# A change to a kernel

A Trainium2 kernel in raw Bass. Each change is traced through the code before it is run; then its result is given, and at the end why.

## The inputs

From the reference program:

~~~python
D_MODEL = 1024
BATCH = 1
SEQ = 256
DEPTH = 2
N_META = 16
EPS = 1e-6
GATE_CLAMP = 1.0 - 1e-6
CONV_DIM = D_MODEL // 2
CONV_K = 31
MLA_HEADS = D_MODEL // 128
Q_RANK = D_MODEL // 4
KV_RANK = D_MODEL // 8
NOPE_DIM = 64
ROPE_DIM = 32
V_DIM = 64
QK_DIM = NOPE_DIM + ROPE_DIM
ROPE_BASE = 10000.0
Q_BLOCK = 128
HGRN_HEADS = D_MODEL // 256
HGRN_DK = 128
HGRN_DV = (D_MODEL // 2) // HGRN_HEADS
HGRN_CHUNK = 64
D_FF = 4 * D_MODEL
N_BRANCH = 3
SPLIT_SIZES = (
    2 * CONV_DIM,
    Q_RANK,
    KV_RANK,
    ROPE_DIM,
    HGRN_HEADS * HGRN_DK,
    HGRN_HEADS * HGRN_DK,
    HGRN_HEADS * HGRN_DV,
    HGRN_HEADS * HGRN_DV,
    N_BRANCH * D_MODEL,
)
SPLIT_POINTS = tuple(int(s) for s in np.cumsum(SPLIT_SIZES)[:-1])
N_IN = int(sum(SPLIT_SIZES))
DEEPNORM_ALPHA = (2.0 * DEPTH) ** 0.25
DEEPNORM_BETA = (8.0 * DEPTH) ** -0.25
LN_EPS = 1e-5
N_ATTN_HEADS = 8
REL_BUCKETS = 32
REL_MAX_DIST = 2048
A_HEADS = 8
A_HEAD_DIM = D_MODEL // 16
A_BLOCK = 128
def setup_inputs(seed=0):
    out = dict(first_inputs(seed))
    for name, value in second_inputs(seed + 1).items():
        if name != "x":
            out[name + "_2"] = value
    return out
def setup_inputs(seed=0):
    import zlib
    import numpy as np
    out = dict(_drawn_inputs(seed))
    spreads = {}
    factors = {'conv_ln_b': 4.386,
     'q_a_norm_g': 3.512,
     'q_norm_g': 3.492,
     'k_norm_g': 3.84,
     'rel_bias_2': 4.632,
     'ab_conv_2': 2.825,
     'ab_head_norm_2': 34.105,
     'c_gate_b_2': 8.0,
     'c_cmp_pos_2': 4.663,
     'moe_br_g_2': 7.07,
     'moe_br_e_2': 26.068}
    for name, (base, spread) in spreads.items():
        noise = np.random.default_rng([zlib.crc32(name.encode()), seed]).standard_normal(out[name].shape)
        drawn = base * np.exp(spread * noise) if base else spread * noise
        out[name] = jnp.asarray(drawn.astype(out[name].dtype))
    for name, factor in factors.items():
        out[name] = (out[name] * factor).astype(out[name].dtype)
    return out
~~~

## The kernel

This version passes the check below. Parts that the changes do not touch are left out, as marked.

~~~python
from contextlib import ExitStack
import numpy as np
import concourse.bass as bass
from concourse import mybir
F32 = mybir.dt.float32
F32R = mybir.dt.float32r
I32 = mybir.dt.int32
ALU = mybir.AluOpType
ACT = mybir.ActivationFunctionType
AX = mybir.AxisListType
D = 1024
KT = D // 128
# ... lines 13 to 195 left out
class Splits:
    def __init__(self):
        self.chunks, self.marks, self.known = [], {}, ()
        self.first, self.routed = {}, {}
        self.slot, self.turn, self.before, self.last = [], [], [], {}
        self.by_pool = []
# ... lines 202 to 208 left out
        before = self.last.get(slot)
# ... lines 210 to 213 left out
    def limit(self, mark):
        begun, n = self.marks[mark]
        count = min(begun - 1 + SPLIT, len(self.chunks))
        while count and self.chunks[count - 1] > n - 2 + RING and self.before[self.chunks[count - 1]] not in self.known:
            count -= 1
        return count
class Follower:
    def __init__(self, splits, split):
        self.splits, self.split, self.next, self.paused = splits, split, 0, False
        self.ceilings = [splits.first["moe", l, "gate", 0, 0] for l in range(2)] + [len(splits.chunks)]
# ... lines 224 to 226 left out
    def one(self):
        self.split(self.next, self.splits.chunks[self.next])
# ... lines 229 to 240 left out
    def take(self, pe, key, bank=None):
# ... lines 242 to 247 left out
        assert key not in self.of, key
# ... lines 249 to 265 left out
def build_program(nc, stream, params, consts, x_in, out, scratch):
    n_chunks = stream.shape[0] // 128
    with ExitStack() as ctx:
# ... lines 269 to 298 left out
        with ExitStack() as parts:
            XK_HI, XK_LO = (sb(f"XK_{p}", 2, D, dtype=F32R, stack=parts) for p in ("HI", "LO"))
            sb("unused_rows", 2 * KT * T - 4 * D, stack=parts)
            X_HI, X_LO = (sb(f"X_{p}", KT, 256, dtype=F32R, stack=parts) for p in ("HI", "LO"))
# ... lines 303 to 328 left out
        hidden_parts += [tuple(t[:, e, :].rearrange("p (j n) -> p j n", j=4) for t in (XK_HI, XK_LO)) for e in range(2)] + [(HL_HI, HL_LO)]
# ... lines 330 to 406 left out
            return cst("ones", 0, m, k)
        ident = lambda k: cst("ident", 0, k, k)
        HT = XT[:, :, N_META:T]
        LOGITS = SQ[:20, 2048:2304]
        banks = Banks(psum, [sem(f"bank_full{b}") for b in range(8)], [sem(f"bank_free{b}") for b in range(8)])
        arrived = [sem(f"weights_arrived{s}") for s in range(ROUTED_RING)]
        w_used, split_hi, split_lo, split_pool, split_used = (sem(n) for n in ("weights_used", "split_hi", "split_lo", "split_pool", "split_used"))
        splits = Splits()
        def ring_slot(n):
            s = splits.slot[n]
            return ring[:, s, :] if s < RING else SQ[:, CHUNK * (s - RING) : CHUNK * (s - RING) + CHUNK]
        block = ctx.enter_context(nc.Block())
        SCHEDULE = schedule()
        @block.tensor
        def _(pe):
            state = {"n": 0, "held": None, "release": []}
            keys = {}
            def filled(done):
                splits.marks[keys.pop(done.name)] = (len(splits.chunks), state["n"])
            def mm(dst, w, x, start=True, stop=True, done=None):
                if isinstance(w, tuple):
                    mm(dst, w[0], x[0], start, False)
                    mm(dst, w[0], x[1], False, False)
                    mm(dst, w[1], x[0], False, stop, done)
                    return
                ins = nc.tensor.matmul(dst, w, x, start=start, stop=stop, skip_group_check=True)
                if done is not None:
                    ins.then_inc(done, 1)
                    filled(done)
                elif state["release"]:
                    ins.then_inc(state["release"].pop(0), 1)
            def turn(dst, src, k, done=None):
                ins = nc.tensor.transpose(dst, src, ident(k))
                if done is not None:
                    ins.then_inc(done, 1)
                    filled(done)
            def columns(w, lo, n):
                return tuple(p[:, lo : lo + n] for p in w) if isinstance(w, tuple) else w[:, lo : lo + n]
            def chunk(split=False, routed=None, by_pool=False):
                n = state["n"]
                splits.place(routed)
                state["n"] += 1
                state["release"] += [state["held"]] if state["held"] is not None else []
                state["held"] = split_used if split else w_used
                if split:
                    i = len(splits.chunks)
                    splits.chunks.append(n)
                    splits.by_pool.append(by_pool)
                    pe.wait_ge(split_pool if by_pool else split_lo, splits.by_pool.count(by_pool))
                    return W_HI[:, i % SPLIT, :], W_LO[:, i % SPLIT, :]
                pe.wait_ge(arrived[splits.slot[n]], 16 * splits.turn[n])
                return ring_slot(n)
            def take(*key, bank=None):
                dst = banks.take(pe, key, bank)
                keys[banks.filled(key).name] = key
                return dst, banks.filled(key)
            def project(key, x, n=T, chunks=1, ready=None, by_pool=False):
                dst, done = take(*key)
                for c in range(chunks):
                    w = chunk(isinstance(x(0), tuple), by_pool=by_pool)
                    for k in range(KT):
                        last = c == chunks - 1 and k == KT - 1
# ... lines 469 to 478 stand in the diff
                            last = c == 3 and k == 1
                            mm(dsts[i][0][:n, :], x(2 * c + k, lo, n), columns(w, 512 * k, 512),
                               c + k == 0, last, dsts[i][1] if last else None)
            def half_projects(key, x, n, parts=range(4), ready=None):
                for c in parts:
                    w = chunk(isinstance(x(0), tuple))
                    for j in range(2):
                        dst, done = take(*key, 2 * c + j)
                        for k in range(4):
                            if ready is not None and (c, j) == (parts[0], 0):
                                ready(k)
                            mm(dst[:, :n], columns(w, 512 * j + 128 * k, 128), x(k), k == 0, k == 3, done if k == 3 else None)
            def column_sums(key, x, kt, n, ready=None):
                dst, done = take(*key)
                for k in range(kt):
                    if ready is not None:
                        ready(k)
                    mm(dst[:, :n], ones(128, 128), x(k), k == 0, k == kt - 1, done if k == kt - 1 else None)
            sq = lambda k, n=T: SQ[:, n * k : n * k + n]
            hn = lambda k: HN[:, k, :]
            hn_parts = lambda k: (HN_HI[:, k, :], HN_LO[k])
            def start():
                dst, done = take("bucket_bias")
                mm(dst[:HEADS, :384], PAR[:BUCKETS, PARAMS["rel"][0] : PARAMS["rel"][0] + HEADS], cst("bucket", rows=BUCKETS), done=done)
                for l in range(DEPTH):
                    dst, done = take("router_offset", l)
                    mm(dst[:, :20], ones(1, 128), par(f"rbias{l}", 1), True, False)
                    for k in range(KT):
                        shift = par(f"lnb0_{l}")[:, k : k + 1].to_broadcast([128, 128])
                        mm(dst[:, :20], shift, par(f"router{l}")[:, 20 * k : 20 * k + 20], False, k == 7, done if k == 7 else None)
            def till(name, before):
                return lambda k: pe.wait_ge(sem(name), before + k + 1)
            def bias():
                pe.wait_ge(sem("hankel"), 16)
                for g in range(4):
                    dst, done = take("bias", g)
                    mm(dst[:, :], cst("flip"), SQ[:, 512 * g : 512 * g + 512], done=done)
            def norm(r):
                if r == 0:
                    pe.wait_ge(sem("loaded"), 32)
                column_sums(("norm", r), sq, KT, T, till("norm_squares", KT * r))
            def conv_in(l):
                banks.hold(("conv_sum", l), 7)
                project(("conv_a", l, 0), hn, ready=till("normed", KT * 2 * l))
                project(("conv_g", l, 0), hn)
                for j in range(1, 4):
                    project(("conv_a", l, j), hn_parts, ready=till("hn_split", KT * l) if j == 1 else None, by_pool=True)
                    project(("conv_g", l, j), hn_parts, by_pool=True)
            def hgrn_in(l):
                for name in ("hf", "hq", "hg", "hi"):
                    for j in range(4):
                        project((name, l, j), hn_parts, by_pool=True)
            def hgrn_rows(l):
                for j in range(4):
                    banks.await_read(pe, ("hi", l, j))
                for i, (lo, n) in enumerate(TOK1):
                    dst, done = take("hi_rows", l, i)
                    for j in range(4):
                        turn(dst[:n, 128 * j : 128 * j + 128], HB[:, j, lo : lo + n], 128, done if j == 3 else None)
            def mla_in(l):
                for j in range(2):
                    project(("cq", l, j), hn_parts, by_pool=True)
                project(("ckv", l), hn_parts, by_pool=True)
                project(("rope", l), hn_parts, by_pool=True)
# ... lines 543 to 548 left out
            def gate(l, b, m):
                at = first_column(l)
                if b == 0:
                    project(("gate", l, b, m), lambda k: (HN_HI[:, k, at:], HN_LO[k][:, at:]), T - at, by_pool=True)
                else:
                    project(("gate", l, b, m), lambda k: HN[:, k, at:], T - at)
# ... lines 555 to 605 left out
            def mla_q(l):
                pe.wait_ge(sem("latents"), 2 * l + 1)
                for g in range(2):
                    w = chunk()
# ... lines 610 to 613 left out
            def mla_kv(l):
                pe.wait_ge(sem("latents"), 2 * l + 2)
                w = chunk()
                for h in range(HEADS):
                    dst, done = take("k", l, h)
                    mm(dst[:NOPE, :T], w[:, 64 * h : 64 * h + 64], CKV[:, :], done=done)
                for i, (lo, n) in enumerate(TOK1):
                    dst, done = take("v", l, i)
                    mm(dst[:n, :], CKV[:, lo : lo + n], w[:, 512:1024], done=done)
            def head_sums(l, which, lo):
                if lo == 0:
                    pe.wait_ge(sem("head_squares"), 2 * l + which + 1)
                row_sums(("head_var", l, which), lambda h: SQ[:QK, T * h : T * h + T], QK, HEADS, lo, lo + 4)
            def key_spread(l, lo):
                if lo == 0:
                    pe.wait_ge(sem("row_roots"), 3 * l + 2)
                for h in range(lo, lo + 4):
                    spread(("head_root", l, h), h, QK, HEADS, MU)
            def query_roots(l):
                pe.wait_ge(sem("row_roots"), 3 * l + 3)
                dst, done = take("query_roots", l)
                for i, (lo, n) in enumerate(TOK1):
                    turn(dst[:n, HEADS * i : HEADS * i + HEADS], HR[:HEADS, lo : lo + n], HEADS, done if i == 2 else None)
            def att_scores(l, h):
                banks.await_read(pe, ("head_root", l, h))
                for i, (lo, n) in enumerate(TOK1):
                    dst, done = take("att", l, h, i)
                    mm(dst[:n, : lo + n], QH[:QK, h, lo : lo + n], KH[:QK, h, : lo + n], done=done)
            def att_turn(l, h):
                pe.wait_ge(sem("att_probs"), HEADS * l + h + 1)
                dst, done = take("att_turned", l, h)
                base = (0, T, T + T - 128)
                for i, (lo, n) in enumerate(TOK1):
                    for s in range(i + 1):
                        k = TOK1[s][1]
                        turn(dst[:k, base[s] + lo - 128 * s : base[s] + lo - 128 * s + n], P2[h % 3][:n, i, 128 * s : 128 * s + k], n,
                             done if (i, s) == (2, 2) else None)
            def att_values(l, p):
                dst, done = take("pv", l, p)
                for h in (2 * p, 2 * p + 1):
                    banks.await_read(pe, ("att_turned", l, h))
                    row = dst[64 * (h % 2) : 64 * (h % 2) + 64, :]
                    for s, (lo, k) in enumerate(TOK1):
                        b = (0, T, T + T - 128)[s]
                        mm(row[:, lo:T], MV[:k, s, 64 * h : 64 * h + 64], PT2[h % 2][:k, b : b + T - lo], s == 0, s == 2,
                           done if (h % 2, s) == (1, 2) else None)
            def mix_out(l):
                at = first_column(l)
                for m in range(KT):
                    project(("mix_out", l, m), (lambda k: (FN_HI[l][:, k, :], FN_LO[l][:, k, :])) if m else (lambda k: MIX[:, k, at:]), T - at,
                            ready=(till("mixed", KT * l), till("mix_split", KT * l))[m] if m < 2 else None)
            def ff1(l, half):
                at = first_column(l)
                for m in range(FH * half, FH * half + FH):
                    project(("ff1", l, m), (lambda k: (FN_HI[l][:, k, :], FN_LO[l][:, k, :])) if m > 1 else (lambda k: HN[:, k, at:]), T - at,
                            ready=(till("normed", KT * (2 * l + 1)), None, till("norm_split", KT * l))[m] if m < 3 else None)
            def ff2(l, half):
                at = first_column(l)
                for m in range(KT):
                    project(("ff2", l, half, m), lambda k: (F1_HI[l][:, k, :], F1_LO[l][:, k, :]), T - at, chunks=2,
                            ready=None if m else till("hidden_split", FT * l + FH * half))
            ht = lambda k: HT[:, k, :]
            x_parts = lambda k: (X_HI[:, k, :], X_LO[:, k, :])
            x_tok = lambda k, lo, n: (X_HI[:, k, lo : lo + n], X_LO[:, k, lo : lo + n])
            ht_tok = lambda k, lo, n: HT[:, k, lo : lo + n]
            TOK2 = [(0, 128), (128, 128)]
# ... lines 680 to 694 stand in the diff
                    dst, done = take("if", g)
                    for k in range(KT):
                        mm(dst[:4, :256], PAR[:, at + 8 * k + 4 * g : at + 8 * k + 4 * g + 4], ht(k), k == 0, k == 7, done if k == 7 else None)
            def gate_rows():
                pe.wait_ge(sem("gate_rows"), 1)
                dst, done = take("gate_cols")
                for i in range(2):
                    for a in range(2):
                        turn(dst[:, 8 * i + 4 * a : 8 * i + 4 * a + 4], ROWS[:4, 1 + a, 128 * i : 128 * i + 128], 4,
                             done if (i, a) == (1, 1) else None)
            def a_scores(h):
                if h == 0:
                    banks.await_read(pe, ("aq", 3))
                    banks.await_read(pe, ("ak", 3))
                rows = slice(64 * (h % 2), 64 * (h % 2) + 64)
                for i in range(2):
                    dst, done = take("a", h, i)
                    mm(dst[:, : 128 * i + 128], AQ[rows, h // 2, 128 * i : 128 * i + 128], AK[rows, h // 2, : 128 * i + 128], done=done)
            def turn_probs(key, ready, count, p):
                pe.wait_ge(sem(ready), count)
                dst, done = take(*key)
                for i, s, b in ((0, 0, 0), (1, 0, 128), (1, 1, 256)):
                    turn(dst[:, b : b + 128], p[:, i, 128 * s : 128 * s + 128], 128, done if s else None)
            def a_turn(h):
                turn_probs(("a_turned", h), "a_probs", h + 1, P[h % 2])
            def a_values(p):
                dst, done = take("a_pv", p)
                for h in (2 * p, 2 * p + 1):
                    banks.await_read(pe, ("a_turned", h))
                    row = dst[64 * (h % 2) : 64 * (h % 2) + 64, :]
                    mm(row[:, 0:256], AV[:, 0, 64 * h : 64 * h + 64], PT[h % 2][:, 0:256], True, False)
                    mm(row[:, 128:256], AV[:, 1, 64 * h : 64 * h + 64], PT[h % 2][:, 256:384], False, True, done if h % 2 else None)
            def b_scores(h):
                if h == 0:
                    pe.wait_ge(sem("bqk_ready"), 1)
                for i in range(2):
                    dst, done = take("b_row", h, i)
                    mm(dst[:, :256], ident(4)[:, h : h + 1].to_broadcast([4, 128]), ROWS[:4, 0, :], done=done)
                    dst, done = take("b", h, i)
                    mm(dst[:, : 128 * i + 128], BC[:, h, 128 * i : 128 * i + 128], BC[:, 4 + h, : 128 * i + 128], done=done)
            def b_turn(h):
                turn_probs(("b_turned", h), "b_weights", h + 1, P[2 + h % 2])
            def b_values(h):
                banks.await_read(pe, ("b_turned", h))
                dst, done = take("b_pv", h)
                mm(dst[:, 0:256], BV[:, 0, 128 * h : 128 * h + 128], PT[2 + h % 2][:, 0:256], True, False)
                mm(dst[:, 128:256], BV[:, 1, 128 * h : 128 * h + 128], PT[2 + h % 2][:, 256:384], False, True, done)
            def b_mean(g):
                for h in (2 * g, 2 * g + 1):
                    banks.await_read(pe, ("b_pv", h))
                dst, done = take("b_mean", g)
                mm(dst[:, :], ones(128, 128), YAB[:, 4 + 2 * g : 6 + 2 * g, :], done=done)
            def b_var(g):
                pe.wait_ge(sem("b_squares"), g + 1)
                dst, done = take("b_var", g)
                mm(dst[:, :], ones(128, 128), SQ[:, 512 * g : 512 * g + 512], done=done)
            def y_out(l):
                def ready(k):
                    if l:
                        banks.await_read(pe, ("c_pv", k))
                    elif k < 4:
                        banks.await_read(pe, ("a_pv", k))
                    else:
                        pe.wait_ge(sem("y_ready"), k - 3)
                for m in range(KT):
                    project(("y_out", l, m), x_parts if m or l else lambda k: YAB[:, k, :], 256,
# ... lines 761 to 763 left out
            def mean_part(r, k):
# ... lines 765 to 768 left out
                mm(dst[:, :256], ones(128, 128), ht(k), k == 0, k == KT - 1, done if k == KT - 1 else None)
# ... lines 770 to 775 left out
            def router_rows(l):
                pe.wait_ge(sem("router_scaled"), l + 1)
                dst, done = take("router_rows", l, bank=2)
                for k in range(KT):
                    if k == KT - 1:
                        mm(dst[:20, :256], par(f"router{l}")[:, 20 * k : 20 * k + 20], ht(k), False, True, done)
                    else:
                        w = par(f"router{l}")[:, 20 * k : 20 * k + 20]
                        ins = nc.tensor.matmul(dst[:20, :256], w, ht(k), start=k == 0, stop=False, skip_group_check=True)
                        ins.then_inc(sem("router_read"), 1)
                pe.wait_ge(sem("before"), l + 1)
# ... lines 787 to 793 left out
            def token_rows(l, i):
                for h in range(2):
                    dst, done = take("x_tok", l, i, h, bank=4 + 2 * i + h)
# ... lines 797 to 806 left out
            def expert_chunk(l, part, e, c):
                splits.first["moe", l, part, e, c] = splits.first["moe", l, "last"] = len(splits.chunks)
                at = EXPERT_CHUNKS * (e % GROUP) + 4 * ("gate", "up", "down").index(part)
                return chunk(True, (l, e // GROUP, at + c))
# ... lines 811 to 823 left out
            def gather(l, k):
                if k == 0:
                    pe.wait_ge(sem("slots_chosen"), l + 1)
                    for i in range(2):
                        for h in range(2):
                            banks.await_read(pe, ("x_tok", l, i, h))
# ... lines 830 to 844 left out
            def wide(l, part, e, c):
# ... lines 846 to 848 left out
                for k in range(2):
                    if (part, e) == ("gate", 0):
                        pe.wait_ge(sem("x_split"), KT * (2 * l + 2) + 2 * c + k + 1)
                    for j in range(4):
                        dst, done = outs[j // 2]
                        last = c == 3 and k == 1
                        mm(dst[:, 256 * (j % 2) : 256 * (j % 2) + 256], columns(w, 512 * k + 128 * j, 128), x_parts(2 * c + k),
# ... lines 856 to 899 left out
            def moe_lead(l):
                splits.marks["moe", l, "start"] = (len(splits.chunks), state["n"])
# ... lines 902 to 914 left out
            def c_in():
                for j in range(4):
                    project(("c_src", j), x_parts if j else ht, 256, ready=(till("ln_done", KT), till("x_split", 3 * KT))[j] if j < 2 else None)
                for j in range(8):
                    project(("c_q", j), x_parts, 256)
                for j in range(4):
                    project(("c_k", j), x_parts, 256)
                tokens(("c_v",), x_tok, TOK2)
                at = PARAMS["wcg"][0]
                for i in range(2):
                    dst, done = take("c_gate", i)
                    mm(dst[:, :24], ones(1, 128), par("cgbias", 1), True, False)
                    for k in range(KT):
                        mm(dst[:, :24], ht_tok(k, 128 * i, 128), PAR[:, at + 24 * k : at + 24 * k + 24], False, k == 7, done if k == 7 else None)
            def compress(s, c):
# ... lines 930 to 933 left out
                w = chunk()
# ... lines 935 to 942 left out
            def c_blocks(s):
                w = chunk()
# ... lines 945 to 996 left out
            for name, *args in SCHEDULE:
                if name in steps:
                    steps[name](*args)
                splits.marks["step", name, *args] = (len(splits.chunks), state["n"])
            splits.known = frozenset(splits.chunks)
# ... lines 1002 to 1009 left out
        def _(act):
# ... lines 1011 to 1023 left out
            def wait_bank(*key):
                return banks.await_(act, key)
# ... lines 1026 to 1130 left out
                fn_free(HAT[:, :n, :, SB * i : SB * i + SB], src, ACT.Copy, ("turned", l, i))
            def hgrn_values(l):
                for h in range(4):
                    evacuate(("ho", l, h), HO[:, h, :T])
                fn(SQ[:, : 4 * T].rearrange("p (h t) -> p h t", h=4), HO[:, :, :T], ACT.Square, sem("hgrn_squares"))
                ready_root()
            def hgrn_norm(l):
                root(("hgrn_var", l), HR[:4, :], T, 128, 4)
            def mla_norm(l):
                root(("cq_var", l), RS[:, :T], T, 256)
                root(("ckv_var", l), MU[:, :T], T, 128)
            def mla_q(l):
                for h in range(HEADS):
                    evacuate(("q", l, h), QH[:QK, h, :], rows=QK)
            def mla_kv(l):
                for h in range(HEADS):
                    evacuate(("k", l, h), KH[:NOPE, h, :], rows=NOPE)
                for i, (_, n) in enumerate(TOK1):
                    evacuate(("v", l, i), MV[:n, i, :], 512, rows=n)
            def head_squares(l, which):
                src = (QH, KH)[which][:QK, :, :].rearrange("p h t -> p (h t)")
                if which:
                    wait_bank("head_var", l, 0)
                fn(SQ[:QK, : HEADS * T], src, ACT.Square, sem("head_squares"))
            def key_rows(l):
                fn(KH[NOPE:QK, :, :], bc(KR[NOPE:QK, None, :], [ROPE, HEADS, T]), ACT.Copy)
            def turned_key_rows(l):
                act.wait_ge(sem("key_turned"), l + 1)
                fn(KH[NOPE:QK, :, :], bc(MU[NOPE:QK, None, :T], [ROPE, HEADS, T]), ACT.Copy, sem("keys_turned"))
            def head_roots(l):
                ready_root()
                wait_bank("hgrn_root", l, 3)
                root(("head_var", l, 0), HR[:HEADS, :], T, QK, HEADS)
                root(("head_var", l, 1), MU[:HEADS, :T], T, QK, HEADS)
            def att_scores(l, h):
                act.wait_ge(sem("att_max"), HEADS * l + h + 1)
                s = 16 * (h % 3)
                for i, (lo, n) in enumerate(TOK1):
                    p = P2[h % 3][:n, i, : lo + n]
                    fn(p, p, ACT.Exp, sem("att_exps"), scale=QUERY_SCALE[:n, i, h : h + 1], bias=SM[:n, s + 4 + i : s + 5 + i], accum_out=SM[:n, s + 8 + i : s + 9 + i])
            def att_turn(l, h):
                src = wait_bank("att_turned", l, h)
                if h >= 2:
                    wait_bank("pv", l, h // 2 - 1)
                n = T + T - 128
                fn(PT2[h % 2][:, :n], src[:, :n], ACT.Copy)
                fn_free(PT2[h % 2][:16, n : n + 16], src[:16, n : n + 16], ACT.Copy, ("att_turned", l, h))
            def att_values(l, p):
                evacuate(("pv", l, p), OT[:, p, :])
            def ff1(l, half):
                for m in range(FH * half, FH * half + FH):
                    if FT * l + m >= 4:
                        act.wait_ge(sem("hidden_split"), FT * l + m - 3)
                    at = first_column(l)
                    evacuate(("ff1", l, m), F1[l][:, m % 4, :], T - at, ACT.Relu)
            def ff2(l, half):
                for m in range(KT):
                    wait_bank("ff2", l, half, m)
                    follow(("ff2", l, half, m))
            def ab_in():
                for j in range(4):
                    evacuate(("aq", j), AQ[:, j, :], 256, scale=A_SCALE)
                for j in range(4):
                    evacuate(("ak", j), AK[:, j, :], 256)
                for i in range(2):
                    evacuate(("av", i), AV[:, i, :], 512)
            def bqk_in(j):
                evacuate(("bqk", j), BIN[:, j, 3:259], 256)
            def bv_in():
                for i in range(2):
                    evacuate(("bv", i), BV[:, i, :], 512)
            def bo_in(j):
                evacuate(("bo", j), SBO[:, j, :], 256)
            def y_chunks():
                follow.paused = False
                follow.to(splits.marks["step", "y_out", 0][0] - (KT - 1) + 2)
            def bo_gates():
                fn(SBO[:, :, :], SBO[:, :, :], ACT.Sigmoid, sem("bo_gates"))
            def b_gates():
                act.wait_ge(sem("forget_abs"), 1)
                fn(ROWS[:4, 5, :], ROWS[:4, 5, :], ACT.Exp, scale=-1.0)
                fn(ROWS[:4, 5, :], ROWS[:4, 5, :], ACT.Ln, sem("forget_logs"), bias=1.0)
            def gate_rows():
                banks.await_read(act, ("gate_cols",))
                floors = COLS[:, :].rearrange("p (i c) -> p i c", i=2)[:, :, 4:8]
                fn(floors, floors, ACT.Exp, sem("floors"))
            def b_conv():
                act.wait_ge(sem("b_convolved"), 1)
                fn(BC[:, :, :], BC[:, :, :], ACT.Silu, sem("b_silu"))
            def a_scores(h):
                act.wait_ge(sem("a_max"), h + 1)
                s = 32 + 16 * (h % 2)
                for i in range(2):
                    p = P[h % 2][:, i, : 128 * i + 128]
                    fn(p, p, ACT.Exp, sem("a_exps"), bias=SM[:, s + 4 + i : s + 5 + i], accum_out=SM[:, s + 8 + i : s + 9 + i])
            def turned(key, dst, before):
                src = wait_bank(*key)
                if before is not None:
                    wait_bank(*before)
                fn_free(dst[:, :384], src[:, :384], ACT.Copy, key)
            def a_turn(h):
                turned(("a_turned", h), PT[h % 2], ("a_pv", h // 2 - 1) if h >= 2 else None)
            def a_values(p):
                evacuate(("a_pv", p), YAB[:, p, :], 256)
            def b_scores(h):
                if h == 0:
                    follow.paused = True
                    act.wait_ge(sem("floors"), 1)
                for i in range(2):
                    act.wait_ge(sem("b_masked"), 2 * h + i + 1)
                    p = P[2 + h % 2][:, i, : 128 * i + 128]
                    fn(p, p, ACT.Exp, sem("b_exps"), bias=COLS[:, 8 * i + h : 8 * i + h + 1])
            def b_turn(h):
                turned(("b_turned", h), PT[2 + h % 2], ("b_pv", h - 2) if h >= 2 else None)
            def b_values(h):
                evacuate(("b_pv", h), YAB[:, 4 + h, :], 256)
            def b_mean(g):
                act.wait_ge(sem("b_centered"), g + 1)
                fn(SQ[:, 512 * g : 512 * g + 512], YAB[:, 4 + 2 * g : 6 + 2 * g, :].rearrange("p h t -> p (h t)"), ACT.Square, sem("b_squares"))
                if g == 0:
                    ready_root()
            def b_root(g):
                root(("b_var", g), AQ[:, 2 * g : 2 * g + 2, :].rearrange("p h t -> p (h t)"), 512, 128, eps=1)
            def layer_norm(r):
                ready_root()
                for k in range(KT):
                    act.wait_ge(sem("ln_centered"), KT * r + k + 1)
                    fn(SQ[:, 256 * k : 256 * k + 256], HT[:, k, :], ACT.Square, sem("ln_squares"))
                root(("ln_var", r), RS[:, :256], 256, D, eps=1)
                l, j = r // 2, r % 2
                if j == 0:
                    evacuate(("iota", l), IOTA[:, :], 128)
                for k in range(KT):
                    act.wait_ge(sem("ln_scaled"), KT * r + k + 1)
# ... lines 1265 to 1268 left out
            def x_high(tiles):
                for k in tiles:
                    fn(X_HI[:, k, :], HT[:, k, :], ACT.Copy, sem("x_hi"))
            def x_tok_high(l, i):
                for h in range(2):
                    fn(XK_HI[:, i, 512 * h : 512 * h + 512], wait_bank("x_tok", l, i, h), ACT.Copy, sem("x_tok_hi"))
# ... lines 1275 to 1332 left out
            def c_in():
# ... lines 1334 to 1339 left out
                follow(("c_v", "chunks"))
# ... lines 1341 to 1392 left out
        def _(dve):
            lane = Lane(dve, sem("vector_step"))
            def split(s, n):
                if splits.by_pool[s]:
# ... lines 1397 to 1409 left out
            def wait_bank(*key):
                return banks.await_(dve, key)
# ... lines 1412 to 1680 left out
            def b_taps(j):
# ... lines 1682 to 1684 left out
                banks.await_read(dve, ("bqk", j))
# ... lines 1686 to 1694 left out
            def masked_max(key, p, src, bias_, acc, first=None):
                if first is not None:
                    wait_bank(*first)
                lane(nc.vector.tensor_tensor_reduce(p, src, bias_, 1.0, NEG, ALU.add, ALU.max, acc))
            def a_scores(h):
                s = 32 + 16 * (h % 2)
                for i in range(2):
                    src = wait_bank("a", h, i)
                    if i == 0 and h >= 2:
                        wait_bank("a_turned", h - 2)
                    ins = nc.vector.tensor_tensor_reduce(P[h % 2][:, i, : 128 * i + 128], src[:, : 128 * i + 128], BIAS_A[:, h, 128 - 128 * i :],
                                                         1.0, NEG, ALU.add, ALU.max, SM[:, s + i : s + i + 1])
                    free(ins, "a", h, i)
                ts(SM[:, s + 4 : s + 6], SM[:, s : s + 2], -1.0, None, ALU.mult, done=sem("a_max"))
            def a_norm(h):
                s = 32 + 16 * (h % 2)
                dve.wait_ge(sem("a_exps"), 2 * (h + 1))
                lane(nc.vector.reciprocal(SM[:, s + 12 : s + 14], SM[:, s + 8 : s + 10]))
                for i in range(2):
                    p = P[h % 2][:, i, : 128 * i + 128]
                    ts(p, p, SM[:, s + 12 + i : s + 13 + i], None, ALU.mult, done=sem("a_probs") if i else None)
            def b_scores(h):
                if h == 0:
                    follow.paused = True
                for i in range(2):
                    src = wait_bank("b_row", h, i)
                    if i == 0 and h >= 2:
                        wait_bank("b_turned", h - 2)
                    n = 128 * i + 128
                    tt(P[2 + h % 2][:, i, :n], src[:, :n], cst("causal", 256 - 128 * i, n), ALU.add, sem("b_masked"))
                    free(nc.vector.memset(SM[:, 31:32], 0.0), "b_row", h, i)
            def b_norm_weights(h):
                s = 144
                for i in range(2):
                    p = P[2 + h % 2][:, i, : 128 * i + 128]
                    dve.wait_ge(sem("b_exps"), 2 * h + i + 1)
                    src = wait_bank("b", h, i)
                    free(nc.vector.tensor_tensor_reduce(p, src[:, : 128 * i + 128], p, 1.0, 0.0, ALU.mult, ALU.add, SM[:, s + i : s + i + 1]), "b", h, i)
                stt(SM[:, s : s + 2], SM[:, s : s + 2], -1.0, SM[:, s : s + 2], ALU.mult, ALU.max)
                floors = COLS[:, :].rearrange("p (i c) -> p i c", i=2)[:, :, 4 + h]
                tt(SM[:, s : s + 2], SM[:, s : s + 2], floors, ALU.max)
                lane(nc.vector.reciprocal(SM[:, s : s + 2], SM[:, s : s + 2]))
                for i in range(2):
                    p = P[2 + h % 2][:, i, : 128 * i + 128]
                    ts(p, p, SM[:, s + i : s + i + 1], None, ALU.mult, done=sem("b_weights") if i else None)
            def y_chunks():
                follow.paused = False
                follow.to(splits.marks["step", "y_out", 0][0] - (KT - 1) + 2)
            def b_mean(g):
                pair = slice(2 * g, 2 * g + 2)
                y = YAB[:, 4 + 2 * g : 6 + 2 * g, :]
                mean(("b_mean", g), AQ[:, pair, :].rearrange("p h t -> p (h t)"), 512, 128)
                tt(y, y, AQ[:, pair, :], ALU.subtract, sem("b_centered"))
            def b_recip(g):
                reciprocal_root(("b_var", g), AQ[:, 2 * g : 2 * g + 2, :])
            def b_scale(g):
                y = YAB[:, 4 + 2 * g : 6 + 2 * g, :]
                tt(y, y, AQ[:, 2 * g : 2 * g + 2, :], ALU.mult)
                if g == 0:
                    dve.wait_ge(sem("bo_gates"), 1)
                for h in (2 * g, 2 * g + 1):
                    stt(YAB[:, 4 + h, :], YAB[:, 4 + h, :], par("abhead")[:, h : h + 1], SBO[:, h, :], ALU.mult, ALU.mult, sem("y_ready"))
# ... lines 1757 to 1763 stand in the diff
            def c_split(h):
                dve.wait_ge(sem("c_high"), h + 1)
                src = wait_bank("c_pv", h)
                free(nc.vector.tensor_tensor(X_LO[:, h, :], src[:, :256], X_HI[:, h, :].bitcast(F32), ALU.subtract), "c_pv", h)
            def y_out(l):
                for m in range(KT):
                    src = wait_bank("y_out", l, m)
                    free(nc.vector.scalar_tensor_tensor(HT[:, m, :], HT[:, m, :], ALPHA, src[:, :256], ALU.mult, ALU.add), "y_out", l, m)
            def layer_norm(r):
                mean(("ln_mean", r), MU[:, :256], 256, D)
                for k in range(KT):
                    tt(HT[:, k, :], HT[:, k, :], MU[:, :256], ALU.subtract, sem("ln_centered"))
                if r % 2:
                    reciprocal_root(("ln_var", r), RS[:, :256])
                    ln_scale(r, range(KT))
                    return
                l = r // 2
                ts(BEF[:, :], cst("causal", 256, 128), 0.0, None, ALU.is_lt, done=sem("before"))
                ts(MS[:, 20:24], cst("rank"), -float(GROUP_ROWS), 4.0 * GROUP_ROWS, ALU.mult, ALU.add)
                reciprocal_root(("ln_var", r), RS[:, :256])
                ln_scale(r, range(2))
                src = wait_bank("router_rows", l)
                ins = nc.vector.tensor_tensor(LOGITS[:, :], src[:20, :256], RS[:20, :256], ALU.mult)
                lane(ins, sem("logits"))
                free(nc.vector.memset(SM[:, 31:32], 0.0), "router_rows", l)
                ln_scale(r, range(2, 4))
            def ln_scale(r, tiles):
                for k in tiles:
                    if r % 2 == 0 and k < KT - 1:
                        dve.wait_ge(sem("router_read"), (KT - 1) * (r // 2) + k + 1)
                    tt(HT[:, k, :], HT[:, k, :], RS[:, :256], ALU.mult, sem("ln_scaled"))
            def first_of(dst, x, top, scratch_, done=None):
                s4 = [128, 2, 4]
                tt(scratch_, x, bc(top, s4), ALU.is_equal)
                tt(scratch_, scratch_, bc(cst("rank")[:, None, :], s4), ALU.mult)
                lane(nc.vector.tensor_reduce(RT[:, 48:50], scratch_, AX.X, ALU.max))
                tt(dst, scratch_, bc(RT[:, 48:50, None], s4), ALU.is_equal, done)
            pair = lambda a, n=4: RT[:, a : a + 2 * n].rearrange("p (i j) -> p i j", i=2)
            def router(l):
                for i in range(2):
                    src = wait_bank("router", l, i)
                    free(nc.vector.tensor_tensor(RT[:, 20 * i : 20 * i + 20], src[:, :20], RC[:, 20 * l : 20 * l + 20], ALU.add), "router", l, i)
                logits = RT[:, 0:40].rearrange("p (i c) -> p i c", i=2)
                lane(nc.vector.tensor_reduce(RT[:, 40:42], logits[:, :, 0:4], AX.X, ALU.max))
                ts(RT[:, 42:44], RT[:, 40:42], -1.0, None, ALU.mult, done=sem("group_max"))
                group = MS[:, 32:40].rearrange("p (i j) -> p i j", i=2)
                first_of(group, logits[:, :, 0:4], RT[:, 40:42, None], pair(72), sem("group_chosen"))
                ln_scale(2 * l, range(4, 6))
            def order(l):
                src = wait_bank("counts", l)
                free(nc.vector.tensor_copy(MS[:, 48:64], src[:, 0:16]), "counts", l)
                tt(MS[:, 0:4], MS[:, 48:52], MS[:, 52:56], ALU.add)
                largest, shape = MS[:, 12:16], [128, 4]
                lane(nc.vector.tensor_reduce(MS[:, 4:5], MS[:, 0:4], AX.X, ALU.max))
                tt(MS[:, 8:12], MS[:, 0:4], bc(MS[:, 4:5], shape), ALU.is_equal)
                tt(MS[:, 8:12], MS[:, 8:12], cst("rank"), ALU.mult)
                lane(nc.vector.tensor_reduce(MS[:, 4:5], MS[:, 8:12], AX.X, ALU.max))
                tt(largest, MS[:, 8:12], bc(MS[:, 4:5], shape), ALU.is_equal)
                tt(MS[:, 24:28], MS[:, 20:24], largest, ALU.mult)
                tt(MS[:, 28:32], MS[:, 20:24], MS[:, 24:28], ALU.subtract)
                lane(nc.vector.tensor_reduce(MS[:, 28:29], MS[:, 24:28], AX.X, ALU.add))
# ... lines 1825 to 1841 left out
            def x_low(l, tiles):
                for k in tiles:
                    dve.wait_ge(sem("x_hi"), KT * l + k + 1)
                    tt(X_LO[:, k, :], HT[:, k, :], X_HI[:, k, :].bitcast(F32), ALU.subtract, sem("x_split"))
            def x_tok_low(l, i):
                for h in range(2):
                    dve.wait_ge(sem("x_tok_hi"), 4 * l + 2 * i + h + 1)
                    at = slice(512 * h, 512 * h + 512)
                    src = wait_bank("x_tok", l, i, h)
                    free(nc.vector.tensor_tensor(XK_LO[:, i, at], src[:, :], XK_HI[:, i, at].bitcast(F32), ALU.subtract), "x_tok", l, i, h)
# ... lines 1852 to 1905 left out
            def split_x(r, tiles=range(KT)):
                for k in tiles:
# ... lines 1908 to 2032 left out
        def _(pool):
            lane = Lane(pool, sem("gpsimd_step"))
            def split(s, n):
                if not splits.by_pool[s]:
# ... lines 2037 to 2073 left out
        def _(sp):
# ... lines 2075 to 2079 left out
            maker = {n: split_pool if by_pool else split_lo for n, by_pool in zip(splits.chunks, splits.by_pool)}
# ... lines 2081 to 2184 left out
def kernel(**inputs):
# ... lines 2186 to 2188 left out
    tokens = np.concatenate([i["meta"], i["x"][0]], axis=0)
    arrays = {
# ... lines 2191 to 2193 left out
        "x": np.ascontiguousarray(tokens.T.reshape(KT, 128, T).transpose(1, 0, 2)),
# ... lines 2195 to 2203 left out
~~~

## The check

Each version is built for the chip and then run in the instruction-level simulator with its race detector on. The run must end, and the outputs must be finite and agree with the reference within bounds. A version can fail by a data race, a semaphore race, a deadlock, NaN or inf, wrong values, a read of memory that it has not written, or a refusal by the build. The simulator fills memory that was never written with NaN and refuses most reads of bytes that still belong to an earlier tile. The race detector takes semaphore waits and drains, with what follows from them, as order. Queue order serves between TensorE's matmuls and transposes, except in the row-tile case below; on another engine it does not order a compute instruction's write after an earlier compute instruction's read, whatever the distance. It also counts as data races, when nothing orders them, two engines on one PSUM bank and 32-partition quadrant, reads included; two matmuls from different row tiles of one tiling mode into one bank and quadrant; and two Pool instructions in which different Q7 cores both read or both write the same 16 partitions, the cores being counted from each operand's start partition. A wait on an engine's compute instruction covers its earlier compute instructions. Most reads of SBUF or PSUM bytes last written under another tensor's name are refused, padding included.

## Change 1, to the kernel above

~~~diff
--- before.py
+++ after.py
@@ -469,10 +469,10 @@
                         if ready is not None:
                             ready(8 * c + k)
                         mm(dst[:, :n], columns(w, 128 * k, 128), x(8 * c + k), c + k == 0, last, done if last else None)
-            def tokens(key, x, tiles):
+            def tokens(key, x, tiles, by_pool=False):
                 dsts = [take(*key, i) for i in range(len(tiles))]
                 for c in range(4):
-                    w = chunk(isinstance(x(0, 0, 128), tuple))
+                    w = chunk(isinstance(x(0, 0, 128), tuple), by_pool=by_pool)
                     splits.marks[(*key, "chunks")] = (len(splits.chunks), state["n"])
                     for i, (lo, n) in enumerate(tiles):
                         for k in range(2):
@@ -680,15 +680,15 @@
             def ab_in():
                 for i, name in enumerate(("aq", "ak")):
                     for j in range(4):
-                        project((name, j), x_parts if i + j else ht, 256,
+                        project((name, j), x_parts if i + j else ht, 256, by_pool=True,
                                 ready=(lambda k: banks.await_read(pe, ("ff2", DEPTH - 1, 1, k)), till("x_split", 0))[j] if i == 0 and j < 2 else None)
-                tokens(("av",), ht_tok, TOK2)
+                tokens(("av",), x_tok, TOK2, by_pool=True)
             def bqk_in(j):
-                project(("bqk", j), ht, 256)
+                project(("bqk", j), x_parts, 256, by_pool=True)
             def bo_in(j):
                 project(("bo", j), ht, 256)
             def bv_in():
-                tokens(("bv",), ht_tok, TOK2)
+                tokens(("bv",), x_tok, TOK2, by_pool=True)
             def if_in():
                 at = PARAMS["wif"][0]
                 for g in range(2):
@@ -1757,7 +1757,8 @@
                 for h in (2 * g, 2 * g + 1):
                     split_y(4 + h)
             def split_a():
-                wait_bank("ak", 3)
+                for i in range(2):
+                    wait_bank("bv", i)
                 for p in range(4):
                     banks.await_read(dve, ("a_pv", p))
                     split_y(p)
~~~

### Trace

1. The diff, hunk by hunk.
- `tokens` gains `by_pool=False` and hands it to `chunk`. It selects `split_pool` or `split_lo` and touches W_HI, W_LO and the ring.
- `ab_in`: `aq` and `ak` pass `by_pool=True`. `av` moves from `ht_tok` to `x_tok`, split by Pool.
- `bqk_in`: `ht` becomes `x_parts`, split by Pool. `bo_in` stays on `ht`.
- `bv_in`: `ht_tok` becomes `x_tok`, split by Pool.
- `split_a` on VectorE: `wait_bank("ak", 3)` becomes waits on `("bv", 0)` and `("bv", 1)`, before X_HI and X_LO tiles 0..3 take the parts of YAB.

2. The new parameter. The call is `chunk(isinstance(x(0, 0, 128), tuple), by_pool=by_pool)`, and `chunk` is declared `chunk(split=False, routed=None, by_pool=False)`. `x_tok(0, 0, 128)` returns a tuple, so `split` is True. The other tuple user, `tokens(("c_v",), x_tok, TOK2)`, keeps the default and stays on `split_lo`. For `aq` tile 0 the lambda is `ht`, `x(0)` is no tuple, and `chunk(False, by_pool=True)` never reaches `splits.by_pool.append`. It waits on `arrived` as before. No count is shifted by an unsplit chunk.

3. Operand shapes. In `tokens`, `x(2 * c + k, lo, n)` gives two [128, 128] F32R slices and `columns(w, 512 * k, 512)` gives two 512-column slices. `mm` expands them to hi·hi with `start`, hi·lo with start False, and lo·hi with `stop` and `done`. At c=0, k=0 the first product alone starts the group; at c=3, k=1 only the third carries `done`. The output is 512 fp32, one bank, as the Trainium skill's PSUM page allows. `("bv", 0)` and `("bv", 1)` are separate takes, open together as before. `bqk` runs 8 tiles by 3 products into 256 columns. The operand kind is that of `c_v` and `c_q`.

4. Are X_HI and X_LO filled before `av`, `bqk` and `bv` read them? In `ab_in`, i=0, j=1 uses `till("x_split", 0)`: k=0 waits for 1, k=4 for 5, k=7 for 8. TensorE therefore passes `x_split` >= 8 before `aq` 2. `av` follows `ak` in the same function. `bqk_in` and `bv_in` are placed by `schedule()`, whose text is left out. Both use the same layout as `aq`, and results after `ab_in` need no further wait. That they stand after `ab_in` is an assumption, supported by the order of the functions and of the ScalarE handlers.

5. The wait counts for Pool chunks. `chunk` appends first, then waits `splits.by_pool.count(by_pool)` on the maker's semaphore. `aq` adds 3 Pool chunks (j=1..3), `ak` 4, `av` 4, `bv` 4, and each `bqk_in(j)` one. The first of them waits for old Pool total + 1 on `split_pool`, the third for + 3, and `av`'s last for + 11. The seven `aq`/`ak` chunks leave the `split_lo` count, so the first `y_out` split chunk waits for a value lower by seven. VectorE's `split` tests `splits.by_pool[s]` and Pool's tests `not splits.by_pool[s]`, so both sides use one list. SP builds `maker` from the same list to choose what releases a ring slot. The sums agree.

6. Can a split slot W_HI[:, i % SPLIT] be overwritten while in use, now that its maker changes from Pool to ScalarE/VectorE? TensorE holds `split_used` for every split chunk, whoever made it, through `state["held"] = split_used if split else w_used`. A switch of maker already occurs when `gate` with b=0 (Pool) comes before `mix_out` (not Pool). The bodies that wait on `split_used` are left out, so this rests on one common counter and no per-maker count is seen to break.

7. Could Pool stand in the way of its own chunks? Pool's body is left out. TensorE would stall in `aq` 1 if Pool, in order, waited on something produced after `aq` before splitting that chunk. The printed lines show no Pool wait in the first A/B steps: masks, maxima, sums and gates appear on ScalarE and VectorE. This stays an unseen risk without a line showing a cycle.

8. The lookahead at `y_chunks`. `splits.marks["step", "y_out", 0][0] - (KT - 1) + 2` is formed from the length of `splits.chunks` after `y_out`. `y_out(0)` has 7 split chunks, so minus 7 gives its first, plus 2 gives two of them. The added `av`, `bqk` and `bv` chunks raise the total before `y_out` and the formula moves with it. ScalarE and VectorE then walk over indices whose maker is Pool; VectorE's `split` tests for that case. A wait there for an older slot concerns `bv` chunks, whose matmuls come before the `b_values` that read BV.

9. `split_a` overwrites X_HI and X_LO tiles 0..3. Who still reads them? Readers now are `aq`, `ak`, `av`, `bqk` and `bv`. The old wait on `("ak", 3)` alone does not cover `bv` and `bqk`. A `bv` group's `done` sits on its last product, and a wait on an engine's compute instruction covers its earlier compute instructions, so `("bv", 1)` covers both groups and everything earlier on TensorE. If `bqk` came after `bv`, VectorE's `b_taps` has `banks.await_read(dve, ("bqk", j))`, which follows ScalarE's read of the finished `bqk` bank. The order of `b_taps` and `split_a` is not printed, though `bqk` feeds the whole B chain.

10. The tail of the function before `split_a` writes tiles 4..7 by `split_y(4 + h)`, with no new wait. Does it race with `bv`? Those tiles hold YAB[:, 4 + h], scaled by VectorE in `b_scale`, after `mean(("b_mean", g), ...)`. `b_mean` on TensorE comes after `banks.await_read(pe, ("b_pv", h))`, hence after `b_values`, which reads BV, the evacuated `bv`. The `bqk` tiles feed BC, which `b_scores` reads after `bqk_ready`. VectorE's wait on the `b_mean` bank therefore covers both sets of reads. This suspicion closes on data dependence.

11. Could the new wait in `split_a` hang? VectorE waits for `bv`, made from chunks that Pool splits and X parts already present. `bv` banks are drained by ScalarE's `bv_in`. VectorE would have to owe an earlier bank to TensorE; that depends on the schedule and no printed line shows it. After `b_scores` the wait is already met.

12. Space and values. No buffer is added. Do other tensors overlay X during `bqk` and `bv`? X_HI and X_LO already live through `ak` and again from `split_y`; the intermediate allocations are left out. The three-product form drops only lo·lo, so the error stays small against the bounds, as for `aq`.

13. Weighing. No fault is found in the printed lines. The riskiest new access is the `bqk`/`bv` read of X tiles 0..3 against `split_a`, closed by `wait_bank("bv", i)`. The remaining risk is a hang through Pool's unseen order or `schedule()`, then an overlay of X. The forecast is a pass.

Verdict before the run: it passes the check (chance of passing: 70 in 100).

### Result

The version deadlocked.

~~~text
DeadlockException: Deadlock detected!
simulate(): machine quiescent with 33 timeline(s) still parked — deadlock:
  core 0 I-17280: parked on SemWait { wait: SyncWait { sync_type: semaphore, id: 103, ant_name: Some("bank_full3"), wait_mode: sem_ge_imm, wait_value: Some(62), wait_reg: None }, receive_overhead_ns: 8 }
  core 0 I-23028: parked on SemWait { wait: SyncWait { sync_type: semaphore, id: 105, ant_name: Some("bank_full5"), wait_mode: sem_ge_imm, wait_value: Some(62), wait_reg: None }, receive_overhead_ns: 7 }
  core 0 I-26606: parked on SemWait { wait: SyncWait { sync_type: semaphore, id: 123, ant_name: Some("split_hi"), wait_mode: sem_ge_imm, wait_value: Some(217), wait_reg: None }, receive_overhead_ns: 35 }
  core 0 I-27232: parked on SemWait { wait: SyncWait { sync_type: semaphore, id: 125, ant_name: Some("split_pool"), wait_mode: sem_ge_imm, wait_value: Some(79), wait_reg: None }, receive_overhead_ns: 0 }
  core 0 I-7975: parked on SemWait { wait: SyncWait { sync_type: semaphore, id: 125, ant_name: Some("split_pool"), wait_mode: sem_ge_imm, wait_value: Some(79), wait_reg: None }, receive_overhead_ns: 29 }
[cut]
~~~

## Trying a fix

Two waits stand at `split_pool` >= 79 and one at `split_hi` >= 217. Pool chunks are 34 per layer before `ab_in` (6 in `conv_in`, 16 in `hgrn_in`, 4 in `mla_in`, likely 8 gates), then 3 `aq`, 4 `ak` and 4 `av`: 68 + 11 = 79, the fourth chunk of `av`. ScalarE has likely not made its high half, as it already waits for an `av` bank, `bank_full3` or `bank_full5`. `limit` allows `begun - 1 + SPLIT` chunks. After `ak` 3 that likely ends at the third `av` chunk, and `tokens` fills no bank before all four. The move of `av` to `x_tok` set this off. A repair must let ScalarE follow the `chunks` mark before it waits for the bank, as its `c_in` does with `("c_v", "chunks")`. `bv_in` has the same slip and needs the same line. Returning `av` and `bv` to unsplit operands would undo the change.

~~~diff
--- before.py
+++ after.py
@@ -1193,4 +1193,5 @@
                 for j in range(4):
                     evacuate(("ak", j), AK[:, j, :], 256)
+                follow(("av", "chunks"))
                 for i in range(2):
                     evacuate(("av", i), AV[:, i, :], 512)
@@ -1198,4 +1199,5 @@
                 evacuate(("bqk", j), BIN[:, j, 3:259], 256)
             def bv_in():
+                follow(("bv", "chunks"))
                 for i in range(2):
                     evacuate(("bv", i), BV[:, i, :], 512)
~~~

With the `chunks` mark, `limit` covers all four chunks, and the reuse of their slots needs only releases by the group's own matmuls, before either bank is full. ScalarE can then make the missing high half, Pool the low half, and TensorE fills both banks. The main risk is `bv_in` standing after `b_scores` 0 in `schedule()`, where `follow.paused` could silence the new call. A hidden race on X or a lookahead stall near `y_out` is possible too. A pass is more likely. Chance of passing: 73 in 100.

The patched version passed the check.

The run confirms that the missing `follow` call was the fault; the patched version was not run on a chip. The patch cures it and gives up nothing. No run tested either hunk alone, so that `bv_in` "needs the same line" is not shown. The messages name no engine, the bodies of `follow` and of ScalarE's `split` are left out, and the gate count, the value of `SPLIT` and what `evacuate` follows are guesses at left-out lines. "needs only releases by the group's own matmuls" is false: if `SPLIT` is 4, `av` reuses the slots of the four `ak` chunks. By `state["release"]`, three of their releases sit on `ak` matmuls and only that of `ak` 3 sits on the first `av` matmul.

## Why change 1 failed

The deciding rule comes from the code: whoever feeds a group must not wait for that group's bank before feeding all of it. Unsplit `av` and `bv` needed no high parts, which protected these lines before the change. A chip would hang too: engines order themselves only by semaphores, and the Trainium skill's hang page names unsatisfiable waits.

The trace in hindsight. Step 7 went wrong: "Could Pool stand in the way of its own chunks?" It looked for Pool waits only and never asked who increments `split_hi`. Step 6 likewise took the maker to change "from Pool to ScalarE/VectorE", though `aq` and `ak` move from VectorE to Pool, and a Pool chunk still needs ScalarE, as the pass with calls added on ScalarE alone bears out.

Step 2 quoted `tokens(("c_v",), x_tok, TOK2)` as the other tuple user but did not look at its consumer. ScalarE's `c_in` has `follow(("c_v", "chunks"))`, and `tokens` sets that mark on each trip. With `limit`, that showed the danger.

Step 5's "+ 11" was right; but "The sums agree" compared counts without asking when the parts are made. Step 11 asked about a hang only for `split_a`. Step 13 left the risk of a hang to Pool's unseen order or `schedule()`, while ScalarE's printed `ab_in` already lacked the call that the patched version adds.

To carry over. When a multi-chunk group whose banks fill only at its last chunk turns from raw to split weights, check that every engine making its parts is sent through all its chunks before waiting on its banks. Compare the consumer code of a group already split the same way.
